# A change to a kernel

A Trainium2 kernel in raw Bass. Each change is traced through the code before it is run; then its result is given, and at the end why.

## The inputs

From the reference program:

~~~python
D_MODEL = 1024
BATCH = 1
SEQ = 512
DEPTH = 2
CHUNK = 64
EPS = 1e-6
D_FF = 2816
SSD_HEADS = 8
SSD_HEAD_DIM = 64
SSD_INNER = SSD_HEADS * SSD_HEAD_DIM
SSD_GROUPS = 2
SSD_STATE = 128
SSD_CONV = 4
SSD_XBC = SSD_INNER + 2 * SSD_GROUPS * SSD_STATE
SSD_HPG = SSD_HEADS // SSD_GROUPS
S5_WIDTH = 512
S5_GROUP = 16
S5_GROUPS = S5_WIDTH // S5_GROUP
S5_STATE = 64
ATT_HEADS = 8
ATT_HEAD_DIM = 64
ATT_WIDTH = ATT_HEADS * ATT_HEAD_DIM
LEFT_CHUNKS = 8
BAND_CHUNKS = LEFT_CHUNKS + 1
BAND = BAND_CHUNKS * CHUNK
MAX_REL = 128
POOL_WINDOWS = (2, 4, 8, 16)
POOL_GROUPS = len(POOL_WINDOWS)
POOL_WIDTH = 512
POOL_GROUP = POOL_WIDTH // POOL_GROUPS
POOL_MAX = max(POOL_WINDOWS)
EVEN_IN = SSD_INNER + SSD_XBC + SSD_HEADS + S5_WIDTH
EVEN_OUT = SSD_INNER + S5_WIDTH
ODD_IN = 3 * ATT_WIDTH + POOL_WIDTH
ODD_OUT = ATT_WIDTH + POOL_WIDTH
N_EVEN = (DEPTH + 1) // 2
N_ODD = DEPTH // 2
DEPTH_2 = 1
HEAD_DIM = 64
N_HEADS = 8
DILATED_GROUPS = ((128, 1), (512, 4), (2048, 16))
def setup_inputs(seed=0):
    out = dict(first_inputs(seed))
    for name, value in second_inputs(seed + 1).items():
        if name != "x":
            out[name + "_2"] = value
    return out
def setup_inputs(seed=0):
    import zlib
    import numpy as np
    out = dict(_drawn_inputs(seed))
    spreads = {}
    factors = {'ssd_conv_b': 2.951,
     'ssd_d': 6.791,
     's5_a_re': 64.0,
     's5_b_re': 2.771,
     's5_b_im': 2.811,
     's5_c_re': 2.834,
     's5_c_im': 2.799,
     's5_b_glu': 8.0,
     'attn_q_norm': 8.0,
     'attn_k_norm': 8.0,
     'attn_rel_bias': 8.0,
     'conv_b_2': 8.0,
     'conv_ln_g_2': 8.0,
     'conv_ln_b_2': 31.849,
     'ln1_b_2': 2.768,
     'ln2_b_2': 2.884}
    for name, (base, spread) in spreads.items():
        noise = np.random.default_rng([zlib.crc32(name.encode()), seed]).standard_normal(out[name].shape)
        drawn = base * np.exp(spread * noise) if base else spread * noise
        out[name] = jnp.asarray(drawn.astype(out[name].dtype))
    for name, factor in factors.items():
        out[name] = (out[name] * factor).astype(out[name].dtype)
    return out
~~~

## The kernel

This version passes the check below. Parts that the changes do not touch are left out, as marked.

~~~python
from contextlib import ExitStack
import numpy as np
import concourse.bass as bass
from concourse import mybir
F32 = mybir.dt.float32
F32R = mybir.dt.float32r
ALU = mybir.AluOpType
ACT = mybir.ActivationFunctionType
AX = mybir.AxisListType
P = 128
S = 512
D = 1024
DC = D // P
# ... lines 14 to 18 left out
RAW = 4
SPLIT = 2
TT = S // P
HD = 64
NEG = -1e30
# ... lines 24 to 28 left out
class Unit:
    def __init__(self, kc, src, x, k0, bank, start=True, stop=True):
        self.kc, self.src, self.x, self.k0 = kc, src, x, k0
        self.bank, self.start, self.stop = bank, start, stop
class Stage:
    def __init__(self, bodies, units, chunks, banks):
        self.bodies, self.units, self.chunks, self.banks = bodies, units, chunks, banks
        self.base = None
        self.begun = False
        self.tokens = {}
class StageSems(ExitStack):
    def __init__(self):
        super().__init__()
        self.handles = []
# ... lines 43 to 45 left out
def stage(f):
    def run(co, *args, **kwargs):
        co.begin()
        f(co, *args, **kwargs)
        co.end()
    return run
class Core:
    def __init__(self, nc, ctx, dram):
# ... lines 54 to 56 left out
        self.X = self.sb("X", [P, DC, S])
        self.Hh = self.sb("Hh", [P, DC, S], F32R)
        self.Hl = self.sb("Hl", [P, DC, S], F32R)
        self.raw = [self.sb(f"raw{j}", [P, HALF * P]) for j in range(RAW)]
        self.wh = [self.sb(f"wh{j}", [P, HALF * P], F32R) for j in range(SPLIT)]
        self.wl = [self.sb(f"wl{j}", [P, HALF * P], F32R) for j in range(SPLIT)]
        self.RS = self.sb("RS", [P, S])
        self.SS = self.sb("SS", [P, S])
        self.ones = self.sb("ones", [P, P])
        self.cols = self.sb("cols", [P, dram["cols"].shape[1]])
        self.mats = self.sb("mats", [P, 4, P])
        self.ident, self.triu, self.heads, self.swap = (self.mats[:, k, :] for k in range(4))
        self.M8 = self.sb("M8", [P, S5G])
        self.skew = self.sb("skew", [P, 40])
        self.PS = ctx.enter_context(nc.psum_tensor("PS", [P, 8, 512], F32))
        self.raw_in = [self.sem(f"raw_in{j}") for j in range(RAW)]
        self.hi_ready = self.sem("hi_ready")
        self.lo_ready = self.sem("lo_ready")
# ... lines 75 to 98 left out
        stage.base = self.stages[-1].base + RAW * self.stages[-1].bodies if self.stages else 0
# ... lines 100 to 109 left out
    def load(self, sp, st, ahead=0):
# ... lines 111 to 113 left out
        first = 2 if ahead else 1
# ... lines 115 to 120 left out
    def split_hi(self, act, st, i, j):
        kw = st.units[j].kc * P
        act.wait_ge(self.raw_in[j], 16 * (st.base // RAW + 1) + 16 * i)
        act.wait_ge(self.unit_done, st.base + j + 1 + RAW * i)
        self.nc.scalar.activation(self.wh[j % SPLIT][:, 0:kw], self.raw[j][:, 0:kw], ACT.Copy).then_inc(self.hi_ready, 1)
    def split_lo(self, dve, st, i, j):
        kw = st.units[j].kc * P
        dve.wait_ge(self.hi_ready, st.base + j + 1 + RAW * i)
        self.nc.vector.tensor_sub(self.wl[j % SPLIT][:, 0:kw], self.raw[j][:, 0:kw],
                                  self.wh[j % SPLIT][:, 0:kw].bitcast(F32)).then_inc(self.lo_ready, 1)
    def multiply(self, pe, st, bank_free, operand=None, after=0, between=None, chunk_ready=None):
        per = RAW // st.chunks
        def token_unit(i, j):
            tokens, bank, lag = st.tokens[i]
            xh, xl = st.units[j].x
            pe.wait_ge(self.lo_ready, st.base + j + 1 + RAW * i)
            for kk in range(2):
                wh, wl = (t[j % SPLIT][:, kk * S:(kk + 1) * S] for t in (self.wh, self.wl))
# ... lines 139 to 149 left out
        def turn(i, begun=0):
            for j, u in enumerate(st.units):
# ... lines 152 to 163 left out
                for k in range(u.kc):
                    if chunk_ready and j == 0:
                        pe.wait_ge(chunk_ready, k + 1)
                    wh = self.wh[j % SPLIT][:, k * P:(k + 1) * P]
                    wl = self.wl[j % SPLIT][:, k * P:(k + 1) * P]
                    first, last = u.start and k == 0, u.stop and k == u.kc - 1
# ... lines 170 to 188 left out
    def following(self, st):
        k = self.stages.index(st) + 1
        return self.stages[k] if k < len(self.stages) and self.stages[k].begun else None
    def begin_next(self, pe, st, chunk_ready, bank_read, summed):
        nxt = self.following(st)
        if nxt is not None:
            self.begin_stage(pe, nxt, chunk_ready, bank_read, summed)
    def begin_stage(self, pe, nxt, chunk_ready, bank_read, summed=None, summed_at=0):
# ... lines 197 to 200 left out
    def begin_unit(self, pe, nxt, j, chunks, bank_read=None, chunk_ready=None, first=True, last=True):
# ... lines 202 to 207 left out
        for n, k in enumerate(chunks):
            if chunk_ready:
                pe.wait_ge(chunk_ready, k + 1)
            wh = self.wh[j % SPLIT][:, k * P:(k + 1) * P]
            wl = self.wl[j % SPLIT][:, k * P:(k + 1) * P]
# ... lines 213 to 219 left out
    def wait_units(self, eng, st, i, c, part=None):
        per = RAW // st.chunks
        j = c * per + (per - 1 if part is None else part)
        eng.wait_ge(self.unit_done, SPLIT + st.base + j + 1 + RAW * i)
    def run(self, eng, st, split, read, early=None, unrolled=False, middle=None, middle_at=RAW - 1, ahead=False,
# ... lines 225 to 260 left out
        nxt = self.following(st) if follow else None
# ... lines 262 to 276 left out
def feed(co, name, x=None):
# ... lines 278 to 284 left out
def copy_stage(co, st, reads, scaled=False, loads=()):
    nc = co.nc
    name = co.tag("copy")
    bank_free = co.sem(f"{name}_bank_free")
    arrived = co.soft_sem(f"{name}_arrived") if loads else None
    scale = Scale(co) if scaled and not st.begun else None
    with nc.Block() as block:
# ... lines 292 to 306 left out
        def _(act):
            act.sem_inc(bank_free, 4)
            def read(i, c):
                if reads and reads(i, c)[0] == "act":
                    co.wait_units(act, st, i, c)
                    reads(i, c)[1](one(co.PS, c)).then_inc(bank_free, 1)
            co.run(act, st, co.split_hi, read, (lambda: scale.act(act)) if scale else None)
        @block.vector
        def _(dve):
            def read(i, c):
                if reads and reads(i, c)[0] == "dve":
                    co.wait_units(dve, st, i, c)
                    reads(i, c)[1](one(co.PS, c)).then_inc(bank_free, 1)
            co.run(dve, st, co.split_lo, read, (lambda: scale.dve(dve)) if scale else None)
def plan_ffn(co, k):
# ... lines 322 to 324 left out
        Unit(DC, lambda i, j=j: gu[bass.ds(RAW * i + j, 1)].rearrange("o p n -> p (o n)"), x, 0, j) for j in range(RAW)
    ], 2, 2))
    down = co.plan(Stage(DC // 2, [
# ... lines 328 to 331 left out
class Residual:
    def __init__(self, co, ctx, st, banks, alpha, beta, gain, SQ=None, split=True):
        name = co.tag("res")
        self.co, self.st, self.banks, self.alpha, self.beta, self.gain, self.split = co, st, banks, alpha, beta, gain, split
        self.SQ = SQ or co.sb(f"{name}_sq", [P, 2, 1, S], ctx=ctx)
        self.bank_free, self.rounded, self.squared, self.added, self.parted = (
            co.sem(f"{name}_{s}") for s in ("bank_free", "rounded", "squared", "added", "parted"))
        self.scale = Scale(co) if gain is not None and co.following(st) is not None else None
    def begin_next(self, pe):
        def bank_read(pe, bank):
            if self.banks <= bank:
                pe.wait_ge(self.bank_free, self.st.banks + DC - RAW + bank - self.banks + 1)
        def summed(pe):
            if self.scale:
                pe.wait_ge(self.added, 2 + DC)
                self.scale.pe(pe)
        self.co.begin_next(pe, self.st, self.parted, bank_read, summed)
    def dve(self, dve, i, c):
        co, v = self.co, self.co.nc.vector
        n = self.st.chunks * i + c
        co.wait_units(dve, self.st, i, c)
        x, ps = co.X[:, n, :], co.PS[:, self.banks + c, :]
        a, b = (x, ps) if self.beta == 1.0 else (ps, x)
        v.scalar_tensor_tensor(x, a, self.alpha * self.beta, b, ALU.mult, ALU.add).then_inc(self.bank_free, 1)
        if self.split:
            if n > 0:
                self.part(dve, n - 1)
            if n == DC - 1:
                self.part(dve, n)
    def part(self, dve, n):
        co, v = self.co, self.co.nc.vector
        x, hi, lo = co.X[:, n, :], co.Hh[:, n, :].bitcast(F32), co.Hl[:, n, :]
        dve.wait_ge(self.rounded, n + 1)
        if self.gain is None:
            v.tensor_sub(lo, x, hi).then_inc(self.parted, 1)
        else:
            k = self.gain + n
            v.scalar_tensor_tensor(lo, x, co.cols[:, k:k + 1], hi, ALU.mult, ALU.subtract).then_inc(self.parted, 1)
    def act(self, act, i, c):
        co = self.co
        n = self.st.chunks * i + c
        if self.split:
            act.wait_ge(self.bank_free, self.st.banks + n + 1)
            k = self.gain
            scale = 1.0 if k is None else co.cols[:, k + n:k + n + 1]
            co.nc.scalar.activation(co.Hh[:, n, :], co.X[:, n, :], ACT.Copy, scale=scale).then_inc(self.rounded, 1)
        if self.gain is not None:
            act.wait_ge(self.added, n + 1)
            co.nc.scalar.activation(self.SQ[:, c % 2], one(co.X, n), ACT.Square).then_inc(self.squared, 1)
    def pool(self, pool):
        co = self.co
        if self.gain is None:
            return
        pool.sem_inc(self.added, 1)
        co.nc.gpsimd.memset(co.SS[:], 0.0).then_inc(self.added, 1)
        st = self.st
        def turn(i):
            for c in range(st.chunks):
                n = st.chunks * i + c
                pool.wait_ge(self.squared, n + 1)
                pool.wait_ge(self.added, n + 2)
                co.nc.gpsimd.tensor_add(co.SS[:].unsqueeze(1), co.SS[:].unsqueeze(1), self.SQ[:, c % 2]).then_inc(self.added, 1)
# ... lines 394 to 413 stand in the diff
        g, X = self.co.nc.gpsimd, self.co.X
        def add(to, a, b, sem, count):
# ... lines 416 to 542 stand in the diff
        self.co = co
        self.summed, self.meaned, self.rooted, self.ready = (
            co.sem(f"{name}_{s}") for s in ("summed", "meaned", "rooted", "ready"))
    def pe(self, pe):
        co = self.co
        co.nc.tensor.matmul(co.PS[:, 7, :], co.ones[:], co.SS[:], start=True, stop=True).then_inc(self.summed, 1)
    def act(self, act):
        act.wait_ge(self.meaned, 1)
        self.co.nc.scalar.activation(self.co.RS[:], self.co.RS[:], ACT.Sqrt).then_inc(self.rooted, 1)
    def dve(self, dve):
        co = self.co
        dve.wait_ge(self.summed, 1)
        co.nc.vector.tensor_scalar(co.RS[:], co.PS[:, 7, :], 1.0 / D, EPS, ALU.mult, ALU.add).then_inc(self.meaned, 1)
        dve.wait_ge(self.rooted, 1)
        co.nc.vector.reciprocal(co.RS[:], co.RS[:]).then_inc(self.ready, 1)
        dve.wait_ge(self.ready, 1)
def rs1(co):
    return co.RS[:].unsqueeze(1)
@stage
def ffn(co, up, down, half, alpha, gain, normed=True, split=True, keep=None, cols=None, norm=None):
    nc = co.nc
    assert half == 1.0 or alpha == 1.0
    with ExitStack() as ctx:
# ... lines 566 to 568 left out
        SG = co.sb(f"{name}_sg", [P, 2, 1, S], ctx=ctx)
        T = co.sb(f"{name}_t", [P, 2, 1, S], ctx=ctx)
        UR = co.sb(f"{name}_ur", [P, 2, 1, S], ctx=ctx)
        for u in down.units:
            u.x = (Gh, Gl)
        gate_read, banks_free, gated, product, rounded, g_ready = (
            co.sem(f"{name}_{s}") for s in ("gate_read", "banks_free", "gated", "product", "rounded", "g_ready"))
        kept = co.soft_sem(f"{name}_kept") if keep is not None else None
        tables = S5Tables(co, co.sb("s5_extra", [P, 1600], ctx=ctx), cols) if cols else None
        scale = Scale(co) if normed and not up.begun else None
        if norm:
# ... lines 580 to 586 stand in the diff
        block = ctx.enter_context(nc.Block())
        @block.sync
        def _(sp):
            if tables:
                tables.load(sp)
            co.load(sp, up, RAW - 1 if scale is None and up is co.stages[0] else 0)
            co.load(sp, down)
            if norm:
                for c in range(DC):
                    sp.wait_ge(res.biased, c + 1)
                    sp.dma_start(co.dram["out"][c * P:(c + 1) * P, :], co.X[:, c, :]).then_inc(out_stored, 16)
                sp.wait_ge(out_stored, 16 * DC)
        @block.tensor
        def _(pe):
# ... lines 601 to 603 left out
            if norm:
                co.multiply(pe, down, res.bank_free, (g_ready, [HALF, FC] * 2),
                            between=lambda n: res.pe(pe, n // 2) if n % 2 else None)
                res.pe_tail(pe)
            else:
                co.multiply(pe, down, res.bank_free, (g_ready, [HALF, FC] * 2))
                res.begin_next(pe)
        @block.gpsimd
        def _(pool):
# ... lines 613 to 616 left out
            res.pool(pool)
            if keep is not None:
                for n in range(DC):
                    pool.wait_ge(res.bank_free, 2 + n + 1)
                    pool.dma_start(keep[:, n, :], co.X[:, n, :]).then_inc(kept, 16)
                pool.wait_ge(kept, 16 * DC)
        @block.scalar
        def _(act):
            def read(i, c):
                n = 2 * i + c
                if normed:
                    act.wait_ge(gate_read, n + 1)
                    nc.scalar.activation(SG[:, c], SG[:, c], ACT.Silu).then_inc(gated, 1)
                else:
                    co.wait_units(act, up, i, c, 0)
                    nc.scalar.activation(SG[:, c], one(co.PS, 2 * c), ACT.Silu).then_inc(gated, 1)
                act.wait_ge(*((product, n + 1) if normed else (banks_free, 2 + n + 1)))
                nc.scalar.activation(one(Gh, n), T[:, c], ACT.Copy).then_inc(rounded, 1)
                if tables:
# ... lines 636 to 643 stand in the diff
        @block.vector
        def _(dve):
            dve.sem_inc(banks_free, 2)
            dve.sem_inc(res.bank_free, 2)
            def read(i, c):
                n = 2 * i + c
                if normed:
                    co.wait_units(dve, up, i, c, 0)
                    nc.vector.tensor_mul(SG[:, c], one(co.PS, 2 * c), rs1(co)).then_inc(gate_read, 1)
# ... lines 653 to 655 left out
                    dve.wait_ge(banks_free, 2 + n + 1)
                    nc.vector.tensor_mul(T[:, c], UR[:, c], SG[:, c]).then_inc(product, 1)
                else:
                    co.wait_units(dve, up, i, c, 1)
                    dve.wait_ge(gated, n + 1)
                    nc.vector.tensor_mul(T[:, c], one(co.PS, 2 * c + 1), SG[:, c]).then_inc(banks_free, 1)
                dve.wait_ge(rounded, n + 1)
                nc.vector.tensor_sub(one(Gl, n), T[:, c], one(Gh, n).bitcast(F32)).then_inc(g_ready, 1)
                if tables:
# ... lines 665 to 672 stand in the diff
                    dve.wait_ge(tables.restored, 16)
                res.dve(dve, i, c)
            co.run(dve, down, co.split_lo, add, unrolled=True, middle=(lambda: res.scale.dve(dve)) if res.scale else None)
@stage
def add_stage(co, st, alpha, gain, split=True):
    nc = co.nc
    with ExitStack() as ctx:
        res = Residual(co, ctx, st, 0, alpha, 1.0, gain, split=split)
        block = ctx.enter_context(nc.Block())
# ... lines 682 to 685 left out
        def _(pe):
            co.multiply(pe, st, res.bank_free)
            res.begin_next(pe)
        @block.gpsimd
        def _(pool):
            res.pool(pool)
        @block.scalar
        def _(act):
            co.run(act, st, co.split_hi, lambda i, c: res.act(act, i, c), unrolled=True,
                   middle=(lambda: res.scale.act(act)) if res.scale else None, ahead=st.begun)
        @block.vector
        def _(dve):
            dve.sem_inc(res.bank_free, 4)
            co.run(dve, st, co.split_lo, lambda i, c: res.dve(dve, i, c), unrolled=True,
                   middle=(lambda: res.scale.dve(dve)) if res.scale else None, ahead=st.begun)
# ... lines 701 to 707 stand in the diff
            co.load(sp, st, RAW - 1)
        @block.tensor
# ... lines 710 to 728 stand in the diff
    st = co.stages[0]
    with ExitStack() as ctx:
        SQ = co.sb("enter_sq", [P, DC, S], ctx=ctx)
        loaded, rounded, squared, added, parted = (co.sem(f"enter_{s}") for s in (
            "loaded", "rounded", "squared", "added", "parted"))
        arrived = [co.sem(f"enter_arrived{c}") for c in range(DC)]
        scale = Scale(co)
        block = ctx.enter_context(nc.Block())
        @block.sync
        def _(sp):
            sp.dma_start(co.cols[:], d["cols"]).then_inc(loaded, 16)
            co.load_unit(sp, st, 0, 0)
            for c in range(DC):
                sp.dma_start(co.X[:, c, :], d["xT"][c * P:(c + 1) * P, :]).then_inc(arrived[c], 16)
# ... lines 743 to 750 left out
        def _(pool):
            nc.gpsimd.memset(co.ones[:], 1.0).then_inc(added, 1)
        @block.tensor
        def _(pe):
            pe.sem_inc(co.unit_done, SPLIT)
            def summed(pe):
                pe.wait_ge(added, DC)
                scale.pe(pe)
            co.begin_stage(pe, st, parted, lambda pe, bank: None, summed, 1)
        @block.scalar
        def _(act):
            def square(c):
                nc.scalar.activation(SQ[:, c], co.X[:, c], ACT.Square).then_inc(squared, 1)
# ... lines 764 to 778 left out
        def _(dve):
            v = nc.vector
            def add(c):
                dve.wait_ge(squared, c + 1)
                dve.wait_ge(added, c)
                v.tensor_add(co.SS[:], SQ[:, 0] if c == 1 else co.SS[:], SQ[:, c]).then_inc(added, 1)
# ... lines 785 to 802 left out
class StepSizes:
    def __init__(self, co, DT, AT, W, cols):
        self.co, self.DT, self.AT, self.W, self.cols = co, DT, AT, W, cols
        self.ready, self.exped, self.pooled, self.filled = (
            co.sem(f"dt_{s}") for s in ("ready", "exped", "pooled", "filled"))
        self.steps = 0
        self.rows = [W[:, n, :] for n in range(6)]
# ... lines 810 to 825 left out
        a.activation(self.rows[1], self.rows[1], ACT.Exp, scale=-1.0).then_inc(self.exped, 1)
# ... lines 827 to 865 left out
        co.sem(f"ein_{s}") for s in ("bank_free", "dt_bank_free", "u_taken", "z_taken", "z_active", "taken", "tapped0",
                                     "tapped", "activated", "cols_done", "cols_read", "x_done", "x_read", "cb_done",
                                     "diagonal", "cb_read", "cut_off"))
# ... lines 869 to 1035 left out
class S5Tables:
    def __init__(self, co, EX, cols):
        self.co, self.cols = co, cols
# ... lines 1039 to 1042 left out
        self.rows = [self.SP[:, k, :] for k in range(16)]
# ... lines 1044 to 1191 left out
    def wrap(self, dve, R, W, last=None):
# ... lines 1193 to 1236 left out
    def inputs(self, dve):
# ... lines 1238 to 1242 left out
        X, Y = (t.rearrange("p (g i) -> p g i", i=16) for t in (self.T1, self.T2))
# ... lines 1244 to 1282 left out
def states_and_heads(co, U, YL, GD, DRIVE, OUT, TOE, V, AT, AC, XDT, CB, XC, Z, cols):
    nc = co.nc
    d = co.dram
    with ExitStack() as ctx:
        SEG = co.sb("sh_seg", [P, 3, TRI], ctx=ctx)
        SB = co.sb("sh_s", [P, 2, 8, NB + 1], ctx=ctx)
        SQ = YL[:].rearrange("p c l b -> p c (l b)")
# ... lines 1290 to 1295 left out
        YB = lambda q: DRIVE[:, 8 * q:8 * q + 4, :].rearrange("p g n -> p (g n)")
# ... lines 1297 to 1319 left out
        def _(pe):
            mm = nc.tensor.matmul
# ... lines 1322 to 1402 left out
        def _(act):
# ... lines 1404 to 1420 left out
            def square(c):
                act.wait_ge(gated, c + 1)
                act.wait_ge(out_done, c + 1)
                nc.scalar.activation(SQ[:, c, :], XC[:, c, :], ACT.Square).then_inc(squared, 1)
            def power(h):
                act.wait_ge(seg_ready, h + 1)
                for t in range(TT - 1):
                    m = nc.scalar.activation(SEG[:, h % 3, OFF[t]:OFF[t] + S - (t + 1) * P],
                                             co.PS[:, 4 + h % 2, (t + 1) * P:], ACT.Exp,
                                             bias=AC[:, 64 + 8 * t + h:65 + 8 * t + h])
# ... lines 1431 to 1525 left out
def finish_halves(co, st, Y, YB, T, SQ, M, cols):
    nc = co.nc
    gain = cols["ssd_norm"]
    nxt = co.following(st)
# ... lines 1530 to 1534 left out
        (squared, summed, rooted, inverted, g_rounded, g_parted, normed, rounded, parted, bank_free, gates, gated) = (
            co.sem(f"fin_{s}") for s in ("squared", "summed", "rooted", "inverted", "g_rounded", "g_parted", "normed",
                                         "rounded", "parted", "bank_free", "gates", "gated"))
# ... lines 1538 to 1619 left out
            def part(c):
                src = Y[:, c, :] if c < 4 else YB[:, c - 4, :]
                dve.wait_ge(rounded, c + 1)
                v.tensor_sub(M[1][:, c, :], src, M[0][:, c, :].bitcast(F32)).then_inc(parted, 1)
# ... lines 1624 to 1643 left out
def to_buffer(co, buf, func=ACT.Copy):
# ... lines 1645 to 1651 left out
    first = feed(co, "ein_u")
# ... lines 1653 to 1655 left out
def even_mixer(co, plan, cols, gain):
# ... lines 1657 to 1659 left out
    with ExitStack() as ctx:
        U = co.sb("U", [P, 4, BL, NB], ctx=ctx)
        YL = co.sb("YL", [P, 4, BL, NB], ctx=ctx)
# ... lines 1663 to 1667 left out
        with ExitStack() as inner:
            DTV = co.sb("DTV", [P, S], ctx=inner)
            AT = co.sb("AT", [P, S], ctx=inner)
            AC = co.sb("AC", [P, 96], ctx=inner)
# ... lines 1672 to 1691 left out
    def __init__(self, co, UU, POOLED, PB, RC):
        self.co, self.UU, self.POOLED, self.PB, self.RC = co, UU, POOLED, PB, RC
        self.pooling = co.sem("pooling")
# ... lines 1695 to 1717 left out
        SQ = co.sb("oi_sq", [P, 2, S], ctx=ctx)
# ... lines 1719 to 1721 left out
        bank_free, u_ready, spread, copied, taken, squared, summed, scaled, rooted, inverted, normed, stored = (
            co.sem(f"oi_{s}") for s in ("bank_free", "u_ready", "spread", "copied", "taken", "squared", "summed", "scaled",
                                        "rooted", "inverted", "normed", "stored"))
# ... lines 1725 to 1777 left out
            def scale(k):
                dve.wait_ge(summed, k + 1)
                if k >= 2:
                    dve.wait_ge(normed, k - 1)
                of_q = k < 4
                v.tensor_scalar(R[:, k % 2, :], co.PS[:, 4 + k % 2, :], 1.0 if of_q else 1.0 / HD,
                                HD * EPS if of_q else EPS, ALU.mult, ALU.add).then_inc(scaled, 1)
# ... lines 1785 to 1817 left out
def chunk_attend(co, QK, V, BIAS, M, POOLED, PW, cols):
# ... lines 1819 to 1821 left out
    with ExitStack() as ctx:
        SC = co.sb("ca_sc", [P, 3, 2, S], ctx=ctx)
        PT = co.sb("ca_pt", [P, 2, 2, S], ctx=ctx)
        ST = co.sb("ca_st", [P, 3, 4, 2], ctx=ctx)
# ... lines 1826 to 1832 left out
        width = lambda k: (steps[k][1] + 1) * P
# ... lines 1834 to 1944 left out
def window_attend(co, QKV, MASK, PTA, PTB, OH, OL, scale, nxt):
# ... lines 1946 to 1948 left out
    with ExitStack() as ctx:
        SC = co.sb("wa_sc", [P, 3, 2, S], ctx=ctx)
        ST = co.sb("wa_st", [P, 3, 4, 2], ctx=ctx)
        scored, masked, negated, powered, inverted, normed, turned, copied, weighted, out_hi, out_lo = (
            co.sem(f"wa_{s}") for s in ("scored", "masked", "negated", "powered", "inverted", "normed", "turned", "copied",
                                        "weighted", "out_hi", "out_lo"))
# ... lines 1955 to 2079 left out
    st = feed(co, "oin")
    st.tokens = {3: (lambda t: slice(t * P, (t + 1) * P), 0, 0)}
    return st, feed(co, "oout")
def odd_mixer(co, plan, cols, gain):
# ... lines 2084 to 2086 left out
    with ExitStack() as ctx:
# ... lines 2088 to 2090 left out
        POOLED = co.sb("POOLED", [P, 4, S], ctx=ctx)
        PW = co.sb("PW", [P, 4, P], ctx=ctx)
        with ExitStack() as tmp:
            UU = co.sb("UU", [P, 4, S], ctx=tmp)
            PB = co.sb("PB", [P, 1, S], ctx=tmp)
            RC = co.sb("RC", [P, 4, 16], ctx=tmp)
# ... lines 2097 to 2104 left out
WINDOW = 2 * P + 4
# ... lines 2106 to 2109 left out
    first, step = 3 - r, WINDOW - 3 + r
    return MASK[:, first:first + 2 * step].rearrange("p (a b) -> p a b", a=2)[:, :, 0:2 * P]
class Convolution:
    def __init__(self, co, U, CV, cols):
        self.co, self.U, self.CV, self.cols = co, U, CV, cols
        self.done = 0
# ... lines 2116 to 2135 left out
        zeroed, bank_free, opened, gated, taken, cosines, sines, done, tapped = (
            co.sem(f"rope_{s}") for s in ("zeroed", "bank_free", "opened", "gated", "taken", "cosines", "sines", "done",
                                          "tapped"))
# ... lines 2139 to 2224 left out
    st = {n: feed(co, n) for n in ("hin", "hin_gate")}
# ... lines 2226 to 2234 left out
def gates_and_norm(co, st, GT, CV, CH, CL, cols):
    nc = co.nc
    gain, bias, width = cols["conv2_g"], cols["conv2_lb"], 4 * P
    with ExitStack() as ctx:
        SQ = co.sb("gn_sq", [P, 4, S], ctx=ctx)
        MR = co.sb("gn_mr", [P, 2, S], ctx=ctx)
        mean, root = MR[:, 0, :], MR[:, 1, :]
        (bank_free, summed, meaned, centered, squared, scaled, rooted, normed, biased, rounded, parted) = (
            co.sem(f"gn_{s}") for s in ("bank_free", "summed", "meaned", "centered", "squared", "scaled", "rooted",
                                        "normed", "biased", "rounded", "parted"))
# ... lines 2245 to 2250 left out
            def total(j):
                if j == RAW:
                    for c in range(4):
                        pe.wait_ge(squared, c + 1)
                        m = nc.tensor.matmul(co.PS[:, 5, :], co.ones[:], SQ[:, c, :], start=c == 0, stop=c == 3)
                    m.then_inc(summed, 1)
# ... lines 2257 to 2341 left out
            def read(i, c):
                act.wait_ge(added, 2 * i + c + 1)
                nc.scalar.activation(one(M[0], 2 * i + c), A[:, c], ACT.Copy).then_inc(rounded, 1)
# ... lines 2345 to 2348 left out
            def read(i, c):
                co.wait_units(dve, st, i, c)
                nc.vector.tensor_mul(A[:, c], one(co.PS, 2 * c), one(GT, 2 * i + c)).then_inc(first, 1)
                nc.vector.tensor_mul(B[:, c], one(co.PS, 2 * c + 1), one(GT, 8 + 2 * i + c)).then_inc(banks_free, 1)
                dve.wait_ge(banks_free, 2 + 2 * i + c + 1)
                nc.vector.tensor_add(A[:, c], A[:, c], B[:, c]).then_inc(added, 1)
                dve.wait_ge(rounded, 2 * i + c + 1)
                nc.vector.tensor_sub(one(M[1], 2 * i + c), A[:, c], one(M[0], 2 * i + c).bitcast(F32)).then_inc(done, 1)
            co.run(dve, st, co.split_lo, read)
def hybrid_mixer(co, st, cols):
    nc = co.nc
    CV = co.X[:, 0:4, :]
    with ExitStack() as ctx:
        OH = co.sb("OH", [P, 4, S], F32R, ctx)
        OL = co.sb("OL", [P, 4, S], F32R, ctx)
        with ExitStack() as inner:
            QKV = co.sb("QKV", [P, 36, S], ctx=inner)
            MASK = co.sb("MASK", [P, MW], ctx=inner)
            with ExitStack() as tmp:
                U = co.sb("conv_u", [P, 4, S + TAPS - 1], ctx=tmp)
# ... lines 2369 to 2532 left out
~~~

## The check

Each version is built for the chip and then run in the instruction-level simulator with its race detector on. The run must end, and the outputs must be finite and agree with the reference within bounds. A version can fail by a data race, a semaphore race, a deadlock, NaN or inf, wrong values, a read of memory that it has not written, or a refusal by the build. The simulator fills memory that was never written with NaN and refuses most reads of bytes that still belong to an earlier tile.

## Change 1, to the kernel above

~~~diff
--- before.py
+++ after.py
@@ -394,20 +394,24 @@
         with pool.Fori(0, st.bodies) as i:
             turn(i)
 class NormedResidual:
-    EARLY, SUM, VAR = 3, 6, 7
-    def __init__(self, co, st, banks, alpha, beta, gain, bias, rows, parts=None, early_at=EARLY):
-        self.co, self.st, self.banks, self.alpha, self.beta = co, st, banks, alpha, beta
-        self.gain, self.bias, self.parts = gain, bias, parts
-        self.early_at = early_at
-        self.KR, self.SQA, self.mean, self.root = rows[0:4]
-        self.D, self.SQ = rows[4:6], rows[6:8]
+    SUM, VAR, SHIFT, ROOT = 6, 7, 4, 5
+    KNOWN = 4
+    SQUARES = {4: (0, 1, 4), 5: (2, 3, 5), 6: (6,), 7: (7,)}
+    ORDER = (0, 1, 4, 2, 3, 5, 6, 7)
+    def __init__(self, co, st, banks, alpha, beta, gain, bias, rows, parts=None, by_pool=()):
+        assert beta == 1.0
+        self.co, self.st, self.banks, self.alpha = co, st, banks, alpha
+        self.gain, self.bias, self.parts, self.by_pool = gain, bias, parts, by_pool
+        self.KR, self.SQA, self.EB, self.SQ = rows[0], rows[1], rows[4], rows[6:8]
+        self.e, self.e2, self.var, self.root, self.rs = (rows[2][:, 4 * k:4 * k + 4] for k in range(5))
+        self.minus, self.spare = rows[2][:, 20:21], rows[2][:, 21:22]
         name = co.tag("nr")
-        (self.bank_free, self.early, self.late, self.guessed, self.shifted, self.squared, self.gathered, self.summed,
-         self.meaned, self.spread, self.rooted, self.scaled, self.centered, self.normed, self.biased, self.rounded,
-         self.parted) = (
+        (self.bank_free, self.known, self.early, self.late, self.guessed, self.ahead, self.shifted, self.squared,
+         self.gathered, self.summed, self.spread, self.rooted, self.scaled, self.copied, self.centered, self.own,
+         self.normed, self.biased, self.rounded, self.parted) = (
             co.sem(f"{name}_{s}") for s in (
-                "bank_free", "early", "late", "guessed", "shifted", "squared", "gathered", "summed", "meaned", "spread",
-                "rooted", "scaled", "centered", "normed", "biased", "rounded", "parted"))
+                "bank_free", "known", "early", "late", "guessed", "ahead", "shifted", "squared", "gathered", "summed",
+                "spread", "rooted", "scaled", "copied", "centered", "own", "normed", "biased", "rounded", "parted"))
     def updated(self, eng, n):
         eng.wait_ge(self.bank_free, self.st.banks + n + 1)
     def pool(self, pool):
@@ -416,127 +420,171 @@
             if count:
                 pool.wait_ge(sem, count)
             g.tensor_add(to, a, b).then_inc(sem, 1)
-        def gather(n):
-            pool.wait_ge(self.squared, n + 1)
-            if n == 1:
+        def gather(k):
+            pool.wait_ge(self.squared, k + 1)
+            if k == 1:
                 add(self.SQA, self.SQ[0], self.SQ[1], self.gathered, 0)
-            elif n > 1:
-                add(self.SQA, self.SQA, self.SQ[n % 2], self.gathered, n - 1)
+            else:
+                add(self.SQA, self.SQA, self.SQ[k % 2], self.gathered, k - 1)
         SSA, SSB = self.co.SS[:], self.co.RS[:]
+        g.memset(self.minus, -float(self.KNOWN)).then_inc(self.known, 1)
         self.updated(pool, 1)
         add(SSA, X[:, 0, :], X[:, 1, :], self.early, 0)
         self.updated(pool, 2)
         add(SSA, SSA, X[:, 2, :], self.early, 1)
+        self.updated(pool, 3)
+        pool.wait_ge(self.early, 2)
+        add(SSB, SSA, X[:, 3, :], self.late, 0)
+        gather(1)
         self.updated(pool, 4)
-        add(SSB, X[:, 3, :], X[:, 4, :], self.late, 0)
-        gather(1)
+        add(SSB, SSB, X[:, 4, :], self.late, 1)
+        for k in (2, 3, 4):
+            gather(k)
         self.updated(pool, 5)
-        add(SSB, SSB, X[:, 5, :], self.late, 1)
-        gather(2)
-        gather(3)
+        add(SSB, SSB, X[:, 5, :], self.late, 2)
+        gather(5)
         self.updated(pool, 6)
-        add(SSB, SSB, X[:, 6, :], self.late, 2)
-        for n in (4, 5, 6):
-            gather(n)
-        pool.wait_ge(self.meaned, 1)
-        for c in range(DC):
-            g.tensor_sub(X[:, c, :], X[:, c, :], self.mean).then_inc(self.centered, 1)
+        add(SSB, SSB, X[:, 6, :], self.late, 3)
+        gather(6)
+        if self.by_pool:
+            pool.wait_ge(self.copied, 1)
+        for c in self.by_pool:
+            g.tensor_sub(X[:, c, :], X[:, c, :], self.EB).then_inc(self.centered, 1)
     def pe(self, pe, n):
-        if n == self.early_at:
+        if n == 3:
             pe.wait_ge(self.early, 2)
             self.co.nc.tensor.matmul(self.co.PS[:, self.SUM, :], self.co.ones[:], self.co.SS[:], start=True,
                                      stop=True).then_inc(self.summed, 1)
     def pe_tail(self, pe):
-        mm, PS, ones = self.co.nc.tensor.matmul, self.co.PS, self.co.ones[:]
+        PS, X = self.co.PS, self.co.X
+        def total(bank, src, col, first=False, last=False):
+            for t in range(TT):
+                m = self.co.nc.tensor.matmul(PS[:, bank, t:t + 1], src[:, t * P:(t + 1) * P], col,
+                                             start=first and t == 0, stop=last and t == TT - 1)
+            return m
+        def over_rows(bank, col):
+            for t in range(TT):
+                m = self.co.nc.tensor.matmul(PS[:, bank, t * P:(t + 1) * P], col[:, t:t + 1].broadcast_to([P, P]),
+                                             self.co.ident, start=True, stop=True)
+            m.then_inc(self.summed, 1)
+        one_col = self.co.ones[:, 0:1]
+        pe.wait_ge(self.known, 1)
         pe.wait_ge(self.guessed, 1)
-        mm(PS[:, self.SUM, :], ones, self.co.SS[:], start=True, stop=False)
-        pe.wait_ge(self.late, 3)
-        mm(PS[:, self.SUM, :], ones, self.co.RS[:], start=False, stop=False)
+        total(self.SUM, self.KR, self.minus, first=True)
+        pe.wait_ge(self.late, 4)
+        total(self.SUM, self.co.RS[:], one_col)
         self.updated(pe, DC - 1)
-        mm(PS[:, self.SUM, :], ones, self.co.X[:, DC - 1, :], start=False, stop=True).then_inc(self.summed, 1)
+        total(self.SUM, X[:, DC - 1, :], one_col, last=True).then_inc(self.summed, 1)
         pe.wait_ge(self.gathered, DC - 2)
-        mm(PS[:, self.VAR, :], ones, self.SQA, start=True, stop=False)
+        total(self.VAR, self.SQA, one_col, first=True)
         pe.wait_ge(self.squared, DC)
-        mm(PS[:, self.VAR, :], ones, self.SQ[(DC - 1) % 2], start=False, stop=True).then_inc(self.summed, 1)
-        if self.parts:
-            self.co.begin_next(pe, self.st, self.parted, self.bank_read, lambda pe: None)
+        total(self.VAR, self.SQ[(DC - 1) % 2], one_col, last=True).then_inc(self.summed, 1)
+        pe.wait_ge(self.spread, 1)
+        over_rows(self.SHIFT, self.e)
+        pe.wait_ge(self.scaled, 1)
+        over_rows(self.ROOT, self.rs)
+    def begin_pair(self, pe, nxt):
+        co = self.co
+        for k in range(DC):
+            for j in range(2):
+                co.begin_unit(pe, nxt, j, (k,), self.bank_read, self.parted if j == 0 else None, first=k == 0,
+                              last=k == DC - 1)
+        co.begin_unit(pe, nxt, 2, range(DC), self.bank_read)
     def bank_read(self, pe, bank):
         if self.banks <= bank:
             pe.wait_ge(self.bank_free, self.st.banks + DC - RAW + bank - self.banks + 1)
-    def chunks(self, n):
-        return {4: (0, 1), 5: (2, 3), 6: (4, 5, 6), 7: (7,)}.get(n, ())
-    def dve(self, dve, i, c):
+    def dve(self, dve, n):
         co, v = self.co, self.co.nc.vector
-        n = self.st.chunks * i + c
-        co.wait_units(dve, self.st, i, c)
-        x, ps = co.X[:, n, :], co.PS[:, self.banks + c, :]
-        a, b = (x, ps) if self.beta == 1.0 else (ps, x)
-        v.scalar_tensor_tensor(x, a, self.alpha * self.beta, b, ALU.mult, ALU.add).then_inc(self.bank_free, 1)
-        if n == self.EARLY + 1:
-            dve.wait_ge(self.summed, 1)
-            v.tensor_scalar(self.KR, co.PS[:, self.SUM, :], 1.0 / (self.EARLY * P), None, ALU.mult).then_inc(self.guessed, 1)
-            dve.wait_ge(self.guessed, 1)
-        for m in self.chunks(n):
-            self.updated(dve, m)
-            if m >= 2:
-                dve.wait_ge(self.squared, m - 1)
-            v.tensor_sub(self.D[m % 2], co.X[:, m, :], self.KR).then_inc(self.shifted, 1)
-    def act(self, act, i, c):
-        n = self.st.chunks * i + c
-        for m in self.chunks(n):
-            act.wait_ge(self.shifted, m + 1)
-            if m >= 2:
-                act.wait_ge(self.gathered, max(m - 2, 1))
-            self.co.nc.scalar.activation(self.SQ[m % 2], self.D[m % 2], ACT.Square).then_inc(self.squared, 1)
-    def dve_tail(self, dve):
-        co, v = self.co, self.co.nc.vector
-        e, width = self.D[0], float(D)
-        def part(c):
-            dve.wait_ge(self.rounded, c + 1)
-            k = self.bias + c
-            v.scalar_tensor_tensor(self.parts[1][:, c, :], co.X[:, c, :], co.cols[:, k:k + 1],
-                                   self.parts[0][:, c, :].bitcast(F32), ALU.add, ALU.subtract).then_inc(self.parted, 1)
+        co.wait_units(dve, self.st, n // self.st.chunks, n % self.st.chunks)
+        x, ps = co.X[:, n, :], co.PS[:, self.banks + n % self.st.chunks, :]
+        if n < self.KNOWN:
+            v.scalar_tensor_tensor(x, x, self.alpha, ps, ALU.mult, ALU.add).then_inc(self.bank_free, 1)
+        else:
+            dve.wait_ge(self.ahead, n - self.KNOWN + 1)
+            v.tensor_add(x, x, ps).then_inc(self.bank_free, 1)
+    def guess(self, dve):
+        dve.wait_ge(self.summed, 1)
+        self.co.nc.vector.tensor_scalar(self.KR, self.co.PS[:, self.SUM, :], 1.0 / (3 * P), None,
+                                        ALU.mult).then_inc(self.guessed, 1)
+        dve.wait_ge(self.guessed, 1)
+    def shift(self, dve, *chunks):
+        for n in chunks:
+            x = self.co.X[:, n, :]
+            if n < self.KNOWN:
+                self.updated(dve, n)
+                if n == 3:
+                    dve.wait_ge(self.late, 1)
+                self.co.nc.vector.tensor_sub(x, x, self.KR).then_inc(self.shifted, 1)
+            else:
+                self.co.nc.vector.scalar_tensor_tensor(x, x, self.alpha, self.KR, ALU.mult,
+                                                       ALU.subtract).then_inc(self.ahead, 1)
+    def read(self, dve, n):
+        self.dve(dve, n)
+        if n == 3:
+            self.guess(dve)
+        self.shift(dve, *{3: (4, 0, 1), 4: (5, 2, 3), 5: (6, 7)}.get(n, ()))
+    def act(self, act, n):
+        for m in self.SQUARES.get(n, ()):
+            k = self.ORDER.index(m)
+            if m < self.KNOWN:
+                act.wait_ge(self.shifted, m + 1)
+            else:
+                self.updated(act, m)
+            if k >= 2:
+                act.wait_ge(self.gathered, max(k - 2, 1))
+            self.co.nc.scalar.activation(self.SQ[k % 2], self.co.X[:, m, :], ACT.Square).then_inc(self.squared, 1)
+    def dve_stats(self, dve):
+        PS, v, width = self.co.PS, self.co.nc.vector, float(D)
         dve.wait_ge(self.summed, 2)
-        v.tensor_scalar(self.mean, co.PS[:, self.SUM, :], 1.0 / width, None, ALU.mult).then_inc(self.meaned, 1)
-        dve.wait_ge(self.meaned, 1)
-        dve.wait_ge(self.squared, DC - 1)
-        v.tensor_sub(e, self.mean, self.KR).then_inc(self.spread, 1)
+        v.tensor_scalar(self.e, PS[:, self.SUM, 0:TT], 1.0 / width, None, ALU.mult).then_inc(self.spread, 1)
         dve.wait_ge(self.spread, 1)
-        v.tensor_mul(e, e, e).then_inc(self.spread, 1)
+        v.tensor_mul(self.e2, self.e, self.e).then_inc(self.spread, 1)
         dve.wait_ge(self.spread, 2)
         dve.wait_ge(self.summed, 3)
-        v.scalar_tensor_tensor(self.root, co.PS[:, self.VAR, :], 1.0 / width, e, ALU.mult, ALU.subtract).then_inc(self.spread, 1)
+        v.scalar_tensor_tensor(self.var, PS[:, self.VAR, 0:TT], 1.0 / width, self.e2, ALU.mult,
+                               ALU.subtract).then_inc(self.spread, 1)
         dve.wait_ge(self.rooted, 1)
-        v.reciprocal(self.root, self.root).then_inc(self.scaled, 1)
-        dve.wait_ge(self.scaled, 1)
-        for c in range(DC):
-            dve.wait_ge(self.centered, c + 1)
-            k = self.gain + c
-            v.scalar_tensor_tensor(co.X[:, c, :], co.X[:, c, :], co.cols[:, k:k + 1], self.root, ALU.mult,
-                                   ALU.mult).then_inc(self.normed, 1)
-            if self.parts and c:
-                part(c - 1)
-        if self.parts:
-            part(DC - 1)
-    def act_tail(self, act):
+        v.reciprocal(self.rs, self.root).then_inc(self.scaled, 1)
+    def center(self, dve, c):
+        x = self.co.X[:, c, :]
+        if c == 0:
+            dve.wait_ge(self.summed, 4)
+        self.co.nc.vector.tensor_sub(x, x, self.co.PS[:, self.SHIFT, :]).then_inc(self.own, 1)
+        dve.wait_ge(self.own, c + 1)
+    def scale(self, dve, c):
+        x = self.co.X[:, c, :]
+        if c == 0:
+            dve.wait_ge(self.summed, 5)
+        if c in self.by_pool:
+            dve.wait_ge(self.centered, self.by_pool.index(c) + 1)
+        self.co.nc.vector.tensor_mul(x, x, self.co.PS[:, self.ROOT, :]).then_inc(self.normed, 1)
+    def part(self, eng, engine, c):
+        eng.wait_ge(self.biased, c + 1)
+        if c:
+            eng.wait_ge(self.parted, c)
+        engine.tensor_sub(self.parts[1][:, c, :], self.co.X[:, c, :],
+                          self.parts[0][:, c, :].bitcast(F32)).then_inc(self.parted, 1)
+    def act_table(self, act):
+        k = self.co.eps
+        self.co.nc.scalar.activation(self.spare, self.co.cols[:, k:k + 1], ACT.Sqrt)
+    def act_root(self, act):
         co, a = self.co, self.co.nc.scalar
         k = co.eps
         act.wait_ge(self.spread, 3)
-        a.activation(self.root, self.root, ACT.Sqrt, bias=co.cols[:, k:k + 1]).then_inc(self.rooted, 1)
-        if self.parts:
-            for c in range(DC):
-                k = self.bias + c
-                act.wait_ge(self.normed, c + 1)
-                a.activation(self.parts[0][:, c, :], co.X[:, c, :], ACT.Identity,
-                             bias=co.cols[:, k:k + 1]).then_inc(self.rounded, 1)
-        else:
-            self.add_bias(act, self.normed)
-    def add_bias(self, act, ready):
+        a.activation(self.root, self.var, ACT.Sqrt, bias=co.cols[:, k:k + 1]).then_inc(self.rooted, 1)
+        if self.by_pool:
+            act.wait_ge(self.summed, 4)
+            a.activation(self.EB, co.PS[:, self.SHIFT, :], ACT.Copy).then_inc(self.copied, 1)
+    def act_affine(self, act):
+        co, a = self.co, self.co.nc.scalar
         for c in range(DC):
-            k = self.bias + c
-            act.wait_ge(ready, c + 1)
-            self.co.nc.scalar.activation(self.co.X[:, c, :], self.co.X[:, c, :], ACT.Identity,
-                                         bias=self.co.cols[:, k:k + 1]).then_inc(self.biased, 1)
+            g, b = (co.cols[:, k + c:k + c + 1] for k in (self.gain, self.bias))
+            x = co.X[:, c, :]
+            act.wait_ge(self.normed, c + 1)
+            if self.parts:
+                a.activation(self.parts[0][:, c, :], x, ACT.Identity, bias=b, scale=g).then_inc(self.rounded, 1)
+                act.wait_ge(self.rounded, c + 1)
+            a.activation(x, x, ACT.Identity, bias=b, scale=g).then_inc(self.biased, 1)
 class Scale:
     def __init__(self, co):
         name = co.tag("scale")
@@ -580,7 +628,7 @@
             MR = co.sb(f"{name}_mr", [P, 2, S], ctx=ctx)
             res = NormedResidual(co, down, 4, alpha, half, *norm, [
                 UR[:, 0, 0, :], UR[:, 1, 0, :], MR[:, 0, :], MR[:, 1, :], T[:, 0, 0, :], T[:, 1, 0, :], SG[:, 0, 0, :],
-                SG[:, 1, 0, :]])
+                SG[:, 1, 0, :]], by_pool=(3, 4, 5, 6, 7))
             out_stored = co.sem(f"{name}_out_stored")
         else:
             res = Residual(co, ctx, down, 4, alpha, half, gain, SQ=SG, split=split)
@@ -636,8 +684,13 @@
                     tables.act(act, n)
             co.run(act, up, co.split_hi, read, (lambda: scale.act(act)) if scale else None, unrolled=tables is not None)
             if norm:
-                co.run(act, down, co.split_hi, lambda i, c: res.act(act, i, c), unrolled=True)
-                res.act_tail(act)
+                def square(i, c):
+                    if 2 * i + c == DC - 1:
+                        res.act_table(act)
+                    res.act(act, 2 * i + c)
+                co.run(act, down, co.split_hi, square, unrolled=True)
+                res.act_root(act)
+                res.act_affine(act)
                 return
             co.run(act, down, co.split_hi, lambda i, c: res.act(act, i, c), unrolled=True,
                    middle=(lambda: res.scale.act(act)) if res.scale else None)
@@ -665,8 +718,12 @@
                     tables.dve(dve, n)
             co.run(dve, up, co.split_lo, read, (lambda: scale.dve(dve)) if scale else None, unrolled=tables is not None)
             if norm:
-                co.run(dve, down, co.split_lo, lambda i, c: res.dve(dve, i, c), unrolled=True)
-                res.dve_tail(dve)
+                co.run(dve, down, co.split_lo, lambda i, c: res.read(dve, 2 * i + c), unrolled=True)
+                res.dve_stats(dve)
+                for c in range(DC):
+                    if c not in res.by_pool:
+                        res.center(dve, c)
+                    res.scale(dve, c)
                 return
             def add(i, c):
                 if tables and i == 0 and c == 0:
@@ -701,7 +758,8 @@
 @stage
 def add_and_norm(co, st, alpha, gain, bias, rows):
     nc = co.nc
-    res = NormedResidual(co, st, 0, alpha, 1.0, gain, bias, rows, (co.Hh, co.Hl), early_at=4)
+    nxt = co.following(st)
+    res = NormedResidual(co, st, 0, alpha, 1.0, gain, bias, rows, (co.Hh, co.Hl))
     with nc.Block() as block:
         @block.sync
         def _(sp):
@@ -710,19 +768,59 @@
         def _(pe):
             co.multiply(pe, st, res.bank_free, between=lambda n: res.pe(pe, n))
             res.pe_tail(pe)
+            res.begin_pair(pe, nxt)
         @block.gpsimd
         def _(pool):
             res.pool(pool)
+            pool.wait_ge(co.lo_ready, nxt.base + 1)
+            pool.wait_ge(co.hi_ready, nxt.base + 2)
+            nc.gpsimd.tensor_sub(co.wl[1][:, 0:DC * P], co.raw[1][:, 0:DC * P],
+                                 co.wh[1][:, 0:DC * P].bitcast(F32)).then_inc(co.lo_ready, 1)
+            for c in range(1, DC - 1):
+                res.part(pool, nc.gpsimd, c)
         @block.scalar
         def _(act):
-            co.run(act, st, co.split_hi, lambda i, c: res.act(act, i, c), unrolled=True, middle=lambda: res.act_tail(act),
-                   middle_at=SPLIT, ahead=st.begun)
-            res.add_bias(act, res.parted)
+            for j in range(RAW):
+                co.split_hi(act, st, 1, j)
+                if j >= 2:
+                    res.act(act, j + 2)
+            co.split_hi(act, nxt, 0, 0)
+            res.act(act, 6)
+            res.act_table(act)
+            res.act(act, 7)
+            co.split_hi(act, nxt, 0, 1)
+            res.act_root(act)
+            res.act_affine(act)
+            co.split_hi(act, nxt, 0, 2)
+            co.split_hi(act, nxt, 0, 3)
         @block.vector
         def _(dve):
             dve.sem_inc(res.bank_free, 4)
-            co.run(dve, st, co.split_lo, lambda i, c: res.dve(dve, i, c), unrolled=True, middle=lambda: res.dve_tail(dve),
-                   middle_at=SPLIT, ahead=st.begun)
+            for n in range(3):
+                res.read(dve, n)
+            co.split_lo(dve, st, 1, 0)
+            res.dve(dve, 3)
+            res.guess(dve)
+            co.split_lo(dve, st, 1, 1)
+            res.shift(dve, 4, 0, 1)
+            res.dve(dve, 4)
+            co.split_lo(dve, st, 1, 2)
+            res.shift(dve, 5, 2, 3)
+            res.dve(dve, 5)
+            co.split_lo(dve, st, 1, 3)
+            res.shift(dve, 6, 7)
+            res.dve(dve, 6)
+            co.split_lo(dve, nxt, 0, 0)
+            res.dve(dve, 7)
+            res.dve_stats(dve)
+            for c in range(DC):
+                res.center(dve, c)
+                res.scale(dve, c)
+                if c == 1:
+                    res.part(dve, nc.vector, 0)
+            res.part(dve, nc.vector, DC - 1)
+            co.split_lo(dve, nxt, 0, 2)
+            co.split_lo(dve, nxt, 0, 3)
 @stage
 def enter(co, gain):
     nc, d = co.nc, co.dram
~~~

### Trace

1. The diff, in order.
- `NormedResidual.__init__`: new row views (`e`, `e2`, `var`, `root`, `rs`, `minus`, `spare` inside `rows[2]`), `EB = rows[4]`, and semaphores `known`, `ahead`, `copied`, `own`.
- `pool`: RS sum now starts from SS, squares gathered by position k, optional centring of chunks in `by_pool`.
- `pe`, `pe_tail`: column sums in banks 6 and 7, row broadcasts in banks 4 and 5. `begin_pair` is new.
- `dve`, `guess`, `shift`, `read`, `act`: X is shifted in place.
- `dve_stats`, `center`, `scale`, `part`, `act_table`, `act_root`, `act_affine` replace the tails.
- `ffn`: `by_pool=(3..7)` and new drivers. `add_and_norm`: hand-written order, with Pool splitting `wl[1]` and making parts 1..6.

2. Is the algebra right? KR = sum(X0..X2)/384. RS = X0+X1+X2+X3 unshifted, plus X4, X5, X6 already shifted by `ahead`. X7 is shifted and is added by PE. Four chunks are unshifted, so 4*128*KR must go. `minus` is -4, summed over 128 partitions, which gives -512 KR. Hence e = mean - KR. All squares are of shifted values, so var = VAR/1024 - e². Values hold. Chunks 4..7 compute alpha*x - KR, then + ps, equal to the old form when beta is 1. The caller's `half` is unseen; `assert beta == 1.0` guards it.

3. Does an in-place shift overwrite X before a reader? Pool reads X0..X2 for `early`. PE waits `early` 2, `guess` waits `summed` 1, and only then does DVE shift 0 and 1. X3 is read by the first `late` add, and `shift(3)` has `dve.wait_ge(self.late, 1)`. X4..X7 are changed by `ahead` before any `updated` reader. `dve(4)` waits `ahead` 1 and `dve(7)` waits 4, in the order (4), (5), (6,7). No early overwrite.

4. Square slots, with ORDER 0,1,4,2,3,5,6,7. k=2 (X4) rewrites SQ[0] and waits `gathered` 1. k=4 (X3) waits 2, the gather of k=2. k=7 (X7) waits 5, the gather of k=5 that read SQ[1]. Pool makes six gathers: 1..6. PE waits `gathered` 6, then `squared` 8, and reads SQ[1]. Counts agree.

5. PSUM flags. `total` sets start only for t=0 of its first call. That clears all written-bits of the bank for four quadrants, so columns 1..3 first overwrite and later calls add, as the Trainium skill's "PSUM — Partial Sum Buffer" states. Shapes: lhsT [128,128], rhs [128,1], out [128,1]. `over_rows` has out[m,n] = e[n]. Each start there clears bits, not the earlier 128 columns. Guess reads bank 6 before PE rewrites it: `pe.wait_ge(self.guessed, 1)`.

6. Banks 4 and 5 in `ffn` are also the down banks. PE has waited `updated(DC-1)`, so `bank_free` covers all eight reads before `over_rows`. In `add_and_norm` the stage uses 0..3. The next unit banks 0..2 are guarded by `bank_read`.

7. `summed` reaches 1 guess, 2 SUM, 3 VAR, 4 SHIFT, 5 ROOT. DVE waits 2, 3, 4, 5 at matching points. `center(0)` follows `summed` 3, hence `squared` 8, so no square still reads X. Pool's centring follows `copied`, after `summed` 4. `own` counts 1..3 in `ffn` for chunks 0..2. `centered` counts 1..5 for 3..7, indexed by `by_pool.index(c) + 1`. Good.

8. Who reads bank 4 at once? In `ffn`, ACT waits `summed` 4 and copies `PS[:, self.SHIFT, :]` to EB. DVE waits `rooted`, then `summed` 4, and `center(0)` reads the same bank. Nothing orders them. Both only read, so no bytes change and no ordinary race exists. The PSUM page warns that ScalarE and VectorE reads in one bank and quadrant collide on silicon. Whether this check reports two reads is not shown. It remains the main risk.

9. EB is T[:,0]. Its up-stage readers finished before `g_ready` completed, and down used that. SQ is SG, free likewise. `minus` is memset at Pool's start in `rows[2]`: MR is fresh in `ffn`. In `add_and_norm` the rows come from an unseen caller.

10. `add_and_norm` order. Only body 1 is split, so body 0 must have been split ahead; `st.begun` is unseen here. ACT: hi(1,0), hi(1,1), hi(1,2), squares 0,1,4, hi(1,3), squares 2,3,5. hi(1,2) needs unit (1,0); `dve(4)` needs that too, after lo(1,1). Square 2 waits `gathered` 1, which needs only chunk 3. hi(1,3) needs unit (1,1), whose lo was made before shift(4,0,1). Last: hi(nxt,0), DVE lo(nxt,0), `dve(7)`. No cycle.

11. `lo_ready` now has two incrementers. Pool waits base+1 from DVE, then `hi_ready` base+2, then writes `wl[1]`. ACT's second split had waited unit_done base+2, so the last reader of `wl[1]` is finished and `raw[1]` has arrived. DVE's next increment comes after `part(7)`, which waits `parted` 7. Pool's parts follow its split in queue order, and part 1 works on the same partitions per core. Completion of later Pool work covers the earlier. Ordered.

12. `parted`: DVE 1, Pool 2..7, DVE 8, each after the first with `eng.wait_ge(self.parted, c)`. Part c waits `biased` c+1, after ACT wrote both Hh and X. The in-place affine waits `rounded` first, and the copy and X use the same scale and bias. PE's pair waits `parted` k+1 on unit 0, and unit 1 follows on the same queue.

13. How many units `begin_stage` used to begin lies in omitted lines; `begin_pair` does three. ACT and DVE/Pool together split all four of nxt, as the old driver's `middle_at=SPLIT` suggests. `act_table` writes `spare`, which nobody reads, and sources a loaded column. Pool touches only SBUF.

14. Forecast: counts, algebra and hand-offs close. The riskiest new access is the pair of bank 4 reads in step 8. `summed` 4 orders both after PE's write, and reads alone leave the results intact. Pool's `wl[1]` is closed by `pool.wait_ge(co.hi_ready, nxt.base + 2)`. A pass is likelier than a reported bank conflict.

Verdict before the run: it passes the check (chance of passing: 66 in 100).

### Result

The version failed with a data race.

~~~text
PsumBankConflict: PSUM bank conflict (core 0): Activation READ(PS) and the earlier DVE READ(PS) both use PSUM bank 4, partitions 0-31, and nothing orders them: the earlier instruction is DVE instruction #1845 and engine Activation is only synchronized with DVE instructions through #1843.
Prior Instruction I-15706 : DVE TensorTensor wait:S[nr_300_summed_310]>=4 out=[dt.float32@X_set:[[4096, 128], [1, 512]]] in=[dt.float32@X_set:[[4096, 128], [1, 512]], dt.float32@PS_set+2048:[[4096, 128], [1, 512]]] op=AluOpType.subtract  update:S[nr_300_own_316]++1
Current Instruction I-15530 : ACT Activation wait:S[nr_300_summed_310]>=4 out=[dt.float32@ffn_293_t_set:[[1024, 128], [1, 512]]] in=[dt.float32@PS_set+2048:[[4096, 128], [1, 512]], 0, 1, 0] func=ActivationFunctionType.Copy  update:S[nr_300_copied_314]++1
~~~

## Trying a fix

Step 8 names this pair: DVE #1845 is `center(0)`, `own`, and the Activation writes EB, `copied`. Both read bank 4 after only `summed` 4, and Activation knows DVE through #1843. The repair can order the reads; DVE waiting for `copied` keeps Pool's centring early.

~~~diff
--- before.py
+++ after.py
@@ -550,4 +550,6 @@
         if c == 0:
             dve.wait_ge(self.summed, 4)
+            if self.by_pool:
+                dve.wait_ge(self.copied, 1)
         self.co.nc.vector.tensor_sub(x, x, self.co.PS[:, self.SHIFT, :]).then_inc(self.own, 1)
         dve.wait_ge(self.own, c + 1)
~~~

`copied` is incremented by the copy itself, so all three DVE reads of bank 4 now follow Activation's only read. No cycle forms: the copy needs `spread` 3 and PE's `summed` 4, both independent of `center`. `add_and_norm` has an empty `by_pool` and skips the wait. Bank 5 has one reader engine. The conflict may have hidden a numerical fault or a race in the later scaling and bias, but steps 2 and 7 support both. Chance of passing: 90 in 100.

The patched version passed the check.

The run confirms that ordering the two bank 4 reads clears the message and that nothing it hid fails the check; the patched version was not run on a chip. It cures the fault and gives up only the overlap of the copy with DVE's first centring. "All three DVE reads of bank 4" is too wide: the down stage reads it too, for even chunks. No other place needs mending.

## Why change 1 failed

The rule comes from the skill page "PSUM — Partial Sum Buffer": two engines in one bank and quadrant at once conflict, read against read included. Before the change only DVE read PSUM in the tail. It wrote `self.mean` to SBUF, and Pool centred X from there.

A chip would be exposed too: when the reads overlap, the page reports `PSUM_COLLISION`, status 1004 and mostly wrong data in the colliding reads, with no arbitration.

The trace in hindsight. Step 8 found the pair and the missing order, then went wrong with "Both only read, so no bytes change and no ordinary race exists", and left the verdict open on "Whether this check reports two reads is not shown". Step 14 added "reads alone leave the results intact", which the PSUM page contradicts: colliding readers mostly get wrong data. The result counts this PSUM bank conflict as a data race. The two `summed` 4 waits and the shared `self.SHIFT` were enough to forecast it.

Step 11's "Completion of later Pool work covers the earlier" holds. Each Q7 core takes Pool instructions in order, and an instruction completes only when all eight cores are done. The completion of Pool's part 6, which raises `parted` to 7, therefore covers the earlier `wl[1]` split. What Pool order does not give is a barrier between cores before the next Pool instruction starts. The patched version leaves these lines as they were and passed.

To carry over. When a change lets two engines access one PSUM bank, reads included, check that a semaphore orders the two accesses or that they use different banks or different quadrants; waiting on the same TensorE increment orders each read only after the write, and the two reads can still conflict.
